# A change to a kernel

A Trainium2 kernel in Tile. Each change is traced through the code before it is run; then its result is given, and at the end why.

## The inputs

From the reference program:

~~~python
D_MODEL = 1024
BATCH = 1
SEQ = 512
DEPTH = 1
MEM_LEN = 256
HD = 64
SB_HEADS = 8
FOX_HEADS = 8
MEM_HEADS = 4
MEM_HD = 128
D_SB = SB_HEADS * HD
D_FOX = FOX_HEADS * HD
D_MEM = MEM_HEADS * MEM_HD
N_BRANCH = 3
D_FF = 4 * D_MODEL
BLOCK_Q = 128
EPS = 1e-6
NEG_INF = -1e30
SPLITS = (D_SB, D_SB, D_SB, D_FOX, D_FOX, D_FOX, FOX_HEADS, D_MEM, N_BRANCH * D_MODEL)
D_IN = sum(SPLITS)
CHUNK = 64
A_HEADS = 8
A_DK = 128
A_DV = 128
A_QK = A_HEADS * A_DK
A_VW = A_HEADS * A_DV
CONV_K = 4
A_CONV_CH = 2 * A_QK + A_VW
B_HEADS = 16
B_DH = 64
B_W = B_HEADS * B_DH
BAND_CHUNKS = 8
BAND_LEN = (BAND_CHUNKS + 1) * CHUNK
MAX_REL = 256
N_REL = (CHUNK - 1) + MAX_REL + 1
M_HEADS = 4
M_DH = D_MODEL // M_HEADS
D_FF_2 = ((8 * D_MODEL + 3 * 256 - 1) // (3 * 256)) * 256
IN_SPLITS = (A_QK, A_QK, A_VW, A_VW, A_HEADS, A_HEADS, B_W, B_W, B_W, D_MODEL, D_MODEL)
N_IN = sum(IN_SPLITS)
_drawn_inputs = setup_inputs
def setup_inputs(seed=0):
    out = dict(first_inputs(seed))
    for name, value in second_inputs(seed + 1).items():
        if name != "x":
            out[name + "_2"] = value
    return out
def setup_inputs(seed=0):
    import zlib
    import numpy as np
    out = dict(_drawn_inputs(seed))
    spreads = {}
    factors = {'g_mix_norm': 5.003,
     'g_mem_norm': 8.0,
     'g_fox_q': 8.0,
     'g_fox_k': 8.0,
     'g_mem_q': 8.0,
     'g_mem_k': 8.0,
     'g_mlp_norm': 3.028,
     'norm_mix_2': 7.69,
     'head_norm_2': 8.0,
     'rel_bias_2': 3.099,
     'norm_xattn_2': 8.0,
     'norm_mem_2': 8.0,
     'norm_ffn_2': 19.347,
     'norm_final_2': 8.059}
    for name, (base, spread) in spreads.items():
        noise = np.random.default_rng([zlib.crc32(name.encode()), seed]).standard_normal(out[name].shape)
        drawn = base * np.exp(spread * noise) if base else spread * noise
        out[name] = __import__('jax').numpy.asarray(drawn.astype(out[name].dtype))
    for name, factor in factors.items():
        out[name] = (out[name] * factor).astype(out[name].dtype)
    return out
~~~

## The kernel

This version passes the check below. Parts that the changes do not touch are left out, as marked.

~~~python
import math
from contextlib import ExitStack, contextmanager
import concourse.bass as bass
import concourse.tile as tile
from concourse import mybir
from concourse.masks import make_identity
F32 = mybir.dt.float32
F32R = mybir.dt.float32r
BF16 = mybir.dt.bfloat16
AF = mybir.ActivationFunctionType
ALU = mybir.AluOpType
AX = mybir.AxisListType
PSUM = bass.MemoryType.PSUM
P = 128
T = 512
D = 1024
EPS = 1e-6
BIG = -float(2.0 ** 100)
class Pair:
    def __init__(self, hi, lo):
        self.hi, self.lo = hi, lo
    def __getitem__(self, idx):
        return Pair(self.hi[idx], self.lo[idx])
class PB:
    def __init__(self, k, nblk, n, name, tag="un"):
        self.n, self.per = n, 2048 // n
        cnt = -(-nblk // self.per)
        self.h = [k.unit(F32R, name + "h", tag) for _ in range(cnt)]
        self.l = [k.unit(F32R, name + "l", tag) for _ in range(cnt)]
    def __getitem__(self, i):
        u, c = i // self.per, (i % self.per) * self.n
        return Pair(self.h[u][:, c:c + self.n], self.l[u][:, c:c + self.n])
    def part(self, c0, nblk, n):
        o = object.__new__(PB)
        o.n, o.per = n, nblk
        o.h, o.l = [self.h[0][:, c0:c0 + nblk * n]], [self.l[0][:, c0:c0 + nblk * n]]
        return o
    def span(self, i, j):
        u, c = i // self.per, (i % self.per) * self.n
        r = lambda t: t[:, c:c + (j - i) * self.n].rearrange("p (a b) -> p a b", b=self.n)
        return Pair(r(self.h[u]), r(self.l[u]))
class K:
    def __init__(self, tc, ctx, A, dbg=None):
        self.tc, self.nc, self.A, self.dbg = tc, tc.nc, A, dbg or {}
        self.uid = 0
        e = ctx.enter_context
        self.const = e(tc.tile_pool(name="const", bufs=1))
        self.wp = e(tc.tile_pool(name="wp", bufs=1))
        self.sm = e(tc.tile_pool(name="sm", bufs=1))
        self.pools, self.cur = {}, "f"
        self.nsp = self.gshare = 0
        self.gd = {}
        self.dp = e(tc.tile_pool(name="dp", bufs=1, space=bass.MemoryType.DRAM))
    NSM = 12
    GSHARE = 2
    ONE = {"un": 10}, {"c": 10, "q": 6, "f": 8}, {"p": 2, "c": 4, "o": 1, "f": 1}
    MIX = {"un": 3}, {"c": 10, "q": 7}, {"p": 2, "c": 2, "o": 1}
    MIX_A = {}, {"v": 6, "n": 3, "f": 12, "d": 4}, {"f": 3}
    MIX_A3 = {"sk": 3}, {"sp": 6, "r": 4, "s": 8, "f": 2}, {"s": 3}
    MIX_B = {"un": 4, "y": 2, "sc": 4}, {"f": 5, "st": 4, "pt": 2, "s": 8, "h": 4}, {"p": 2, "f": 1, "s": 4, "c": 1}
    BAND = 64.0
    CHAIN = 68.0
    AHEAD = 2000
    HEAD = 8.0
    TAIL = {"un": 10}, {"c": 12, "f": 12}, {"p": 2, "c": 3, "f": 3}
    NRAW, NW = 3, 4
    @contextmanager
    def phase(self, units=None, tmp=None, ps=None):
        nm = self.nm
        with self.tc.tile_pool(name=nm("un"), bufs=1) as up, self.tc.tile_pool(name=nm("tmp"), bufs=1) as tp, \
                self.tc.tile_pool(name=nm("psp"), bufs=1, space=PSUM) as pp:
            old = dict(self.pools)
            for kind, pool, d in (("u", up, units), ("t", tp, tmp), ("p", pp, ps)):
                for tag, n in (d or {}).items():
                    self.pools[kind + tag] = (pool, kind + tag, n)
            yield
            self.pools = old
    @contextmanager
    def lane(self, name):
        old, self.cur = self.cur, name
        yield
        self.cur = old
    def weave(self, *streams, rest=None):
        live = [[0.0, lane, g, w] for lane, g, w in streams]
        while any(s[2] is not rest for s in live):
            s = min(live, key=lambda x: x[0])
            with self.lane(s[1]):
                try:
                    s[0] += next(s[2]) / s[3]
                except StopIteration:
                    live.remove(s)
    def drain(self, g):
        for _ in g:
            pass
    def alloc(self, key, shape, dt, name):
        pool, tag, n = self.pools[key]
        return pool.tile(shape, dt, name=self.nm(name), tag=tag, bufs=n)
    def nm(self, s):
        self.uid += 1
        return f"{s}_{self.uid}"
    def unit(self, dt=F32, name="un", tag="un"):
        return self.alloc("u" + tag, [P, 2048], dt, name)
    def t2(self, dt=F32, name="t2", shape=None, lane=None):
        t = self.alloc("t" + (lane or self.cur), [P, 512], dt, name)
        return t if shape is None else self._view(t, shape)
    def small(self, n, name="sm", dt=F32):
        assert n <= 16
        return self.sm.tile([P, 16], dt, name=self.nm(name), tag="sm" + self.cur, bufs=self.NSM)[:, :n]
    def ps(self, shape=None, name="ps"):
        t = self.alloc("p" + self.cur, [P, 512], F32, name)
        return t if shape is None else self._view(t, shape)
    def pp(self, shape=None, name="pp"):
        t = self.alloc("pp", [P, 512], F32, name)
        return t if shape is None else self._view(t, shape)
    def _view(self, t, shape):
        n = 1
        for s in shape:
            n *= s
        v = t[:, :n]
        if len(shape) == 1:
            return v
        names = "abcd"[: len(shape)]
        return v.rearrange("p (" + " ".join(names) + ") -> p " + " ".join(names), **{c: s for c, s in zip(names, shape)})
    def consts(self):
        nc, cp = self.nc, self.const
        self.idf = cp.tile([P, P], F32, name="idf")
        make_identity(nc, self.idf)
        self.idb = cp.tile([P, P], BF16, name="idb")
# ... lines 129 to 131 left out
        self.mask_sb = cp.tile([P, P], BF16, name="mask_sb")
# ... lines 133 to 135 left out
        self.mask_ca = cp.tile([P, P], BF16, name="mask_ca")
# ... lines 137 to 143 left out
        self.ntri = cp.tile([P, P], F32R, name="ntri")
# ... lines 145 to 147 left out
        self.nones = cp.tile([P, P], F32R, name="nones")
        nc.vector.tensor_copy(self.nones, m4)
        self.sel = cp.tile([P, 8], F32R, name="sel")
        self.nsel = cp.tile([P, 8], F32R, name="nsel")
# ... lines 152 to 159 left out
        self.ones = cp.tile([P, 1], F32, name="ones")
        nc.gpsimd.memset(self.ones, 1.0)
        self.half = cp.tile([P, 32], F32, name="half")
        nc.gpsimd.memset(self.half, -0.5)
    def col(self, ap, n, name):
        t = self.const.tile([P, n], F32, name=name)
        self.nc.scalar.dma_start(t, ap.rearrange("(k p) -> p k", p=P))
        return t
    def hi(self, out, in_, scale=1.0, eng="a"):
        if eng == "a":
            self.nc.scalar.activation(out, in_, AF.Copy if isinstance(scale, float) else AF.Identity, scale=scale)
        elif eng == "v":
            if isinstance(scale, float) and scale == 1.0:
                self.nc.vector.tensor_copy(out, in_)
            else:
                self.nc.vector.tensor_scalar(out, in_, scale, None, op0=ALU.mult)
        else:
            self.nc.gpsimd.tensor_copy(out, in_)
    def lo(self, out, in_, hi, scale=1.0, eng="v"):
        if isinstance(scale, float) and scale == 1.0:
            (self.nc.vector if eng == "v" else self.nc.gpsimd).tensor_tensor(out, in_, hi, op=ALU.subtract)
        else:
            self.nc.vector.scalar_tensor_tensor(out, in_, scale, hi, op0=ALU.mult, op1=ALU.subtract)
    def split(self, pair, in_, scale=1.0, eh="a", el="v"):
        self.hi(pair.hi, in_, scale, eh)
        self.lo(pair.lo, in_, pair.hi, scale, el)
    def mm3(self, out, a, b, start=False, stop=False):
        mm = self.nc.tensor.matmul
        mm(out, lhsT=a.hi, rhs=b.hi, start=start, stop=False, skip_group_check=True)
        mm(out, lhsT=a.hi, rhs=b.lo, start=False, stop=False, skip_group_check=True)
        mm(out, lhsT=a.lo, rhs=b.hi, start=False, stop=stop, skip_group_check=True)
    def mm(self, out, lhsT, rhs, start=False, stop=False):
        self.nc.tensor.matmul(out, lhsT=lhsT, rhs=rhs, start=start, stop=stop, skip_group_check=True)
    def table(self, name):
        self.tc.keep_in_program_order(self.nc.scalar.preload_act_table_set(name))
    def wslab(self, w, cols, kc=8):
        nc = self.nc
        tot = sum(n for _, n in cols)
        for k0 in range(0, kc, 4):
            nk = min(4, kc - k0)
            raw = self.wp.tile([P, nk, tot], F32, name=self.nm("raw"), tag="raw", bufs=self.NRAW)
            o = 0
            for c, n in cols:
                nc.sync.dma_start(raw[:, :, o:o + n], w[k0 * P:(k0 + nk) * P, c:c + n].rearrange("(k p) c -> p k c", p=P))
                o += n
            for k in range(0, nk, 2):
                hi = self.wp.tile([P, 2, tot], F32R, name=self.nm("whi"), tag="whi", bufs=self.NW)
                lo = self.wp.tile([P, 2, tot], F32R, name=self.nm("wlo"), tag="wlo", bufs=self.NW)
                self.nsp += 1
                self.split(Pair(hi, lo), raw[:, k:k + 2, :], el="g" if self.nsp % 4 < self.gshare else "v")
                yield k0 + k, 2, Pair(hi, lo)
    def proj_fm(self, w, cols, hT, evac, kc=8, n=T, halves=False):
        tot = sum(m for _, m in cols)
        nb = (tot + P - 1) // P
        pss = [self.pp(name="pf") for _ in range(nb)]
        if halves:
            ws = list(self.wslab(w, cols, kc))
            for h in range(2):
                c = slice(h * n // 2, (h + 1) * n // 2)
                for i in range(nb):
                    for k0, nk, wc in ws:
                        for k in range(nk):
                            kk = k0 + k
                            self.mm3(pss[i][:, c], wc[:, k, i * P:i * P + P], hT[kk][:, c], start=kk == 0 and h == 0, stop=kk == kc - 1)
                    if h:
                        evac(i, pss[i])
            return
        for k0, nk, wc in self.wslab(w, cols, kc):
            for i in range(nb):
                m = min(P, tot - i * P)
                for k in range(nk):
                    kk = k0 + k
                    self.mm3(pss[i][:m, :n], wc[:, k, i * P:i * P + m], hT[kk][:, :n], start=kk == 0, stop=kk == kc - 1)
                if k0 + nk == kc:
                    evac(i, pss[i])
    def proj_nat(self, w, cols, hT, evac, kc=8, nt=4, halves=False):
        banks = [self.pp([2, 256], name="pn") for _ in range(nt // 2)]
        ws = self.wslab(w, cols, kc)
        for ts, ws in [((b, b + 1), list(ws)) for ws in (list(ws),) for b in range(0, nt, 2)] if halves else [(range(nt), ws)]:
            for k0, nk, wc in ws:
                for t in ts:
                    for k in range(nk):
                        kk = k0 + k
                        self.mm3(banks[t // 2][:, t % 2, :], hT[kk][:, t * P:(t + 1) * P], wc[:, k, :],
                                 start=(kk == 0 and t % 2 == 0), stop=kk == kc - 1)
                    if k0 + nk == kc and t % 2:
                        evac(t // 2, banks[t // 2])
    def rstd(self, out, ss, n, scale):
        nc = self.nc
        nc.vector.tensor_scalar(out, ss, scale, EPS, op0=ALU.mult, op1=ALU.add)
        nc.gpsimd.tensor_tensor(out, out, self.half[:, :n], op=ALU.pow)
    def row_rstd(self, xs):
        nc = self.nc
        jk = self.t2(F32, "jk")
        ss = self.small(2, "ss")
        nc.scalar.activation(jk, xs[0], AF.Square, accum_out=ss[:, 0:1])
        nc.scalar.activation(jk, xs[1], AF.Square, accum_out=ss[:, 1:2])
        r = self.small(1, "rs")
        nc.vector.tensor_add(r, ss[:, 0:1], ss[:, 1:2])
        self.rstd(r, r, 1, 1.0 / D)
        return r
    def norm_T(self, xs, g_row, dst, t):
        nc = self.nc
        r = self.row_rstd(xs)
        for hf in range(2):
            xn = self.t2(F32, "xn")
            nc.vector.scalar_tensor_tensor(xn, xs[hf], r, g_row[hf],
                                           op0=ALU.mult, op1=ALU.mult)
            with self.lane("c"):
                tp = self.ps([4, P], name="tp")
            for c in range(4):
                nc.tensor.transpose(tp[:, c, :], xn[:, c * P:(c + 1) * P], self.idf)
            self.split(dst.span(hf * 4, hf * 4 + 4)[:, :, t * P:(t + 1) * P], tp)
    def block1(self):
        nc, A = self.nc, self.A
        x = A["x"][0]
        w_in = A["w_in"][0]
        with self.tc.high_priority():
            xr = self.load_x(x, pieces=2)
            g_row = self.wide("g_mix_norm")
        self.consts()
        hT = self.norm_all(xr, g_row)
# ... lines 282 to 303 left out
        self.mkd, self.mvd = (self.dp.tile([2, P, 2048], F32, name=self.nm("md")) for _ in range(2))
        self.out_add(A["w_out"][0], mg, xr)
        self.dump("x1", xr)
        hT = self.norm_all(xr, "g_mlp_norm")
# ... lines 308 to 311 left out
        hT = self.norm_all(xr, "norm_mix_2")
# ... lines 313 to 316 left out
        self.mTd = self.dp.tile([2, P, 2048], F32, name="mTd")
# ... lines 318 to 320 left out
    def load_x(self, x, tag="un", pieces=1):
        xr = []
        for b in range(2):
            u = self.unit(F32, "xr", tag).rearrange("p (a d) -> p a d", a=2)
            for i in range(0, 2, 2 // pieces):
                a = slice(i, i + 2 // pieces)
                self.nc.sync.dma_start(u[:, a], x[b * 256:(b + 1) * 256, :].rearrange("(b p) d -> p b d", p=P)[:, a])
            xr.append(u)
        return xr
    def spill_x(self, xr):
        xd = self.dp.tile([T, D], F32, name=self.nm("xd"))
        for b in range(2):
            self.nc.sync.dma_start(xd[b * 256:(b + 1) * 256, :].rearrange("(b p) d -> p b d", p=P), xr[b])
        return xd
    def out_add(self, w, src, xr, kc=8, last=True):
        nc = self.nc
        for c in range(0, D, 256):
            def ev(b, ps, c=c):
                dst = xr[b][:, :, c:c + 256]
                nc.vector.tensor_add(dst, dst, ps)
            self.proj_nat(w, [(c, 256)], src, ev, kc, halves=last and c == D - 256)
    def norm_all(self, xr, g):
        g_row = self.wide(g) if isinstance(g, str) else g
        hT = PB(self, 8, T, "hT", "h")
        for t in range(4):
            xt = xr[t // 2][:, t % 2, :]
            self.norm_T([xt[:, 0:512], xt[:, 512:]], g_row, hT, t)
        return hT
    def mlp1(self, hT, xr):
        nc, A = self.nc, self.A
        up, dn = A["w_ff_up"][0], A["w_ff_down"][0]
        for g in range(4):
            U = PB(self, 8, T, "U")
            for sl in range(4):
                def ev(i, ps, sl=sl):
                    r = self.t2(name="relu")
                    nc.scalar.activation(r, ps, AF.Relu)
                    nc.vector.scalar_tensor_tensor(r, ps, 0.0, r, op0=ALU.max, op1=ALU.mult)
                    self.split(U[2 * sl + i], r)
                self.proj_fm(up, [(g * D + sl * 256, 256)], hT, ev, halves=g + sl == 0)
            self.out_add(dn[g * D:(g + 1) * D, :], U, xr, last=g == 3)
    def branch(self, *a, **kw):
        self.drain(self.branch_steps(*a, **kw))
    def branch_steps(self, w_in, gcol, w, O, kc, hT, merged, first=False, mg=None, ahead=1):
        nc = self.nc
        pend = []
        def gates(c):
            gt = []
            def ev(i, ps):
                g = self.t2(name="gate")
                nc.scalar.activation(g, ps, AF.Tanh, scale=0.5)
                gt.append(g)
            self.proj_fm(w_in, [(gcol + c, 256)], hT, ev)
            pend.append(gt)
        todo = list(range(0, D, 256))
        for _ in range(ahead):
# ... lines 377 to 383 left out
            def ev2(i, ps, c=c):
                m = merged[c // P + i]
                if first:
                    nc.vector.scalar_tensor_tensor(m, gt[i], 1.0, ps, op0=ALU.add, op1=ALU.mult)
                    return
                nc.vector.scalar_tensor_tensor(gt[i], gt[i], 1.0, ps, op0=ALU.add, op1=ALU.mult)
                nc.gpsimd.tensor_tensor(m, m, gt[i], op=ALU.add)
                if mg is not None:
                    self.split(mg[c // P + i], m, 0.5)
            self.proj_fm(w, [(c, 256)], O, ev2, kc=kc)
            yield 10.0
    def fmap(self, name, tag="un"):
        mu = [self.unit(F32, name, tag) for _ in range(2)]
        return [mu[i // 4][:, (i % 4) * T:(i % 4 + 1) * T] for i in range(8)]
    def qk_nat(self, w, c0, hT, dst, gcol, dh, nt=4):
        nc = self.nc
        ng = 256 // dh
        for sl in range(2):
# ... lines 402 to 418 left out
    def gain_col(self, ap, n, name, mult=None):
        t = self.const.tile([P, 1], F32, name=name)
        for r in range(0, P, n):
            self.nc.scalar.dma_start(t[r:r + n, :], ap.rearrange("o n -> n o"))
        if mult is not None:
            self.nc.vector.tensor_scalar(t, t, mult, None, op0=ALU.mult)
        return t
    TRI = {0: (0, 0), 1: (1, 0), 3: (1, 384), 2: (2, 0)}
    def causal_steps(self, scores, V, vcols, dest, biases=None):
# ... lines 428 to 431 left out
        st = [self.small(12, "st") for _ in range(2)]
# ... lines 433 to 460 left out
        for a in range(2):
            O = self.ps_o()
            for bank in ((0,), (1, 3), (2,)):
# ... lines 464 to 469 left out
                PT = Pair(self.t2(F32R, "pth")[:, :wid], self.t2(F32R, "ptl")[:, :wid])
# ... lines 471 to 475 left out
    def ps_o(self):
        return self.alloc("po", [P, 512], F32, "o")
    def score_pair(self, zs, q, k, i, first):
        n = (i + 1) * P
        for x, y in (("hi", "hi"), ("hi", "lo"), ("lo", "hi")):
            for a, z in enumerate(zs):
                r = slice(64 * a, 64 * a + 64)
                self.mm(z, getattr(q, x)[r, i * P:n], getattr(k, y)[r, :n], start=first)
            first = False
    def forgetting(self, hT):
        nc, A = self.nc, self.A
        w_in = A["w_in"][0]
        V = self.heads_v(w_in, 2560, hT)
# ... lines 489 to 493 left out
        for p in range(4):
            def scores(i, zs, first, p=p):
                n = (i + 1) * P
                self.score_pair(zs, q[p], k[p], i, first)
                for a, z in enumerate(zs):
                    h, f = 2 * p + a, slice(64 * a, 64 * a + 40)
                    self.mm(z, self.Fst[f, i * P:n], self.sel[f, h:h + 1].to_broadcast([40, n]))
                    self.mm(z, self.nsel[f, h:h + 1].to_broadcast([40, P]), self.Fst[f, :n])
                    self.mm(z[:, i * P:], self.idb, self.mask_ca)
# ... lines 503 to 505 left out
    def mem_head(self, qs, ks, scale, V, vcols, dests):
        nc = self.nc
        st = self.small(12, "st")
# ... lines 509 to 526 left out
        PT = []
# ... lines 528 to 534 left out
        for c0, dest in zip(vcols, dests):
            O = self.ps(name="o")
# ... lines 537 to 539 left out
    def _flat(self, x):
        return x.rearrange("p a b -> p (a b)")
    def mem_norm(self, mem, g):
        g_row = self.wide(g)
        mT = PB(self, 8, 256, "mT")
        for t in range(2):
            xs = [self.t2(name="ms") for _ in range(2)]
            for hf in range(2):
                self.nc.sync.dma_start(xs[hf], mem[t * P:(t + 1) * P, hf * 512:(hf + 1) * 512])
            self.norm_T(xs, g_row, mT, t)
        return mT
    def memory(self, hT):
        A = self.A
        w_in, wkv = A["w_in"][0], A["w_mem_kv"][0]
        gq = self.gain_col(A["g_mem_q"], 128, "gmq")
        gk = self.gain_col(A["g_mem_k"], 128, "gmk")
# ... lines 556 to 559 left out
        for sl in range(2):
            def ev(b, ps, sl=sl):
                self.split(mv.span(0, 2)[:, :, sl * 256:(sl + 1) * 256], ps)
            self.proj_nat(wkv, [(512 + sl * 256, 256)], mT, ev, nt=2)
        q = PB(self, 4, T, "mq")
        self.qk_nat(w_in, 3080, hT, q, gq, 128)
        with self.lane("c"):
            for h in range(4):
                self.mem_head([q[h]], [mk[h]], 128 ** -0.5, mv, [h * P], [q[h]])
        return q
    def mix2(self, hT):
        A = self.A
        w_in = A["w_in_2"][0]
        self.od = self.dp.tile([4, P, 8, P], F32, name="od")
        self.obd = self.dp.tile([2, 8, P, T], F32, name="obd")
        self.spill()
        self.gshare = self.GSHARE
        with self.phase(*self.MIX):
            band = self.band(hT)
            with self.phase(*self.MIX_A):
                for half in range(2):
                    self.weave(("f", self.prep(half, hT), 86.0), ("c", band, self.BAND), rest=band)
            with self.phase(*self.MIX_A3):
                self.weave(("s", self.solve(), 95.0), ("c", band, 230.0 - 2 * self.BAND), ("f", self.fill_z(hT), 80.0))
        self.gshare = 0
        with self.phase(*self.MIX_B):
            O_b = self.load_ob()
            self.dump("ob", O_b)
            y = self.fmap("y", "y")
            ga = self.gates(w_in, 7184, hT)
            O_a = []
            self.weave(("s", self.chain_a(O_a), self.CHAIN), ("f", self.fill_b(ga, O_b, y), 80.0))
            O_a, = O_a
            if "uo" in self.dbg:
                self.nc.gpsimd.dma_start(self.dbg["uo"], self.od)
            self.dump("oa", O_a)
            yg = PB(self, 8, T, "yg")
            self.drain(self.gated(A["w_a_out_2"][0], O_a, 7184, y, mg=yg))
            xr = self.load_x(self.xd, "y")
            mT = PB(self, 8, 256, "mT", "sc")
            for l in range(2):
                self.nc.sync.dma_start((mT.h, mT.l)[l][0].bitcast(F32), self.mTd[l])
            self.out_add(A["w_o_2"][0], yg, xr)
            self.dump("x3", xr)
            self.xd = self.spill_x(xr)
            hT = self.norm_all(xr, "norm_xattn_2")
            self.mem_values(mT, (512, 768))
            return hT
    def fill_z(self, hT):
        yield from self.silu_z(hT)
        yield from self.gates(self.A["w_in_2"][0], 8208, hT)
    def fill_b(self, ga, O_b, y):
        yield from ga
        yield from self.gated(self.A["w_b_out_2"][0], O_b, 8208, y, first=True)
    def chain_a(self, out):
        yield from self.scan()
        O = PB(self, 8, T, "oa", "sc")
        out.append(O)
        with self.lane("h"):
            self.head_norm(1)
        yield self.HEAD
        yield from self.finish_a(O)
    def gates(self, w_in, gcol, hT):
        gd = self.gd[gcol] = self.dp.tile([8, P, T], F32, name=self.nm("gd"))
        for sl in range(4):
            def ev(i, ps, sl=sl):
                g = self.t2(name="gate")
                self.nc.scalar.activation(g, ps, AF.Tanh, scale=0.5)
                self.nc.sync.dma_start(gd[2 * sl + i], g)
            self.proj_fm(w_in, [(gcol + sl * 256, 256)], hT, ev)
            yield 10.0
    def gated(self, w, O, gcol, merged, first=False, mg=None):
        nc = self.nc
        for sl in range(4):
            gt = [self.t2(name="gate") for _ in range(2)]
            for i in range(2):
                nc.sync.dma_start(gt[i], self.gd[gcol][2 * sl + i])
            def ev(i, ps, sl=sl, gt=gt):
                m = merged[2 * sl + i]
                if first:
                    nc.vector.scalar_tensor_tensor(m, gt[i], 1.0, ps, op0=ALU.add, op1=ALU.mult)
                    return
                nc.vector.scalar_tensor_tensor(gt[i], gt[i], 1.0, ps, op0=ALU.add, op1=ALU.mult)
                nc.gpsimd.tensor_tensor(m, m, gt[i], op=ALU.add)
                self.split(mg[2 * sl + i], m, 0.5)
            self.proj_fm(w, [(sl * 256, 256)], O, ev)
            yield 10.0
    def tail2(self, hT, out):
        A = self.A
        xr = self.load_x(self.xd)
        O = self.xattn(hT)
        self.out_add(A["w_mo_2"][0], O, xr)
        self.dump("x4", xr)
        hT = self.norm_all(xr, "norm_ffn_2")
        self.mlp2(hT, xr)
        self.final(xr, out)
    def load_ob(self):
        O_b = PB(self, 8, T, "ob")
        for l, us in ((0, O_b.h), (1, O_b.l)):
            for i, u in enumerate(us):
                self.nc.sync.dma_start(u.bitcast(F32).rearrange("p (a b) -> p a b", b=T), self.obd[l, 4 * i:4 * i + 4].rearrange("a p b -> p a b"))
        return O_b
    def masks2(self):
        nc, cp = self.nc, self.const
# ... lines 664 to 668 left out
        self.mL, self.mP = cp.tile([P, 64], F32, name="mL"), cp.tile([P, 64], F32, name="mP")
# ... lines 670 to 673 left out
        self.mD = cp.tile([P, 4, 32], F32, name="mD")
        nc.gpsimd.memset(self.mD, 0.0)
        self.mO = cp.tile([P, 4, 32], F32, name="mO")
# ... lines 677 to 684 left out
        tp = self.ps(name="cwt")
        nc.tensor.transpose(tp[:, :P], cw[:, :P], self.idf)
        self.cw = cp.tile([P, 96], F32, name="cwc")
        nc.vector.tensor_copy(self.cw, tp[:, :96])
    def rel_table(self):
# ... lines 690 to 697 left out
        rd = self.dp.tile([16, 640], F32, name="revd")
        nc.sync.dma_start(rd, rev)
        self.rev = self.dp.tile([16, P, 640], F32, name="revs")
        for h in range(0, 16, 4):
            nc.scalar.dma_start(self.rev[h:h + 4], rd[h:h + 4].unsqueeze(1).to_broadcast([4, P, 640]))
    def gates2_load(self):
        nc, A = self.nc, self.A
        w_in = A["w_in_2"][0]
# ... lines 706 to 709 left out
        W = Pair(*(self.t2(F32R, "wabs")[:, :320].rearrange("p (k c) -> p k c", c=40) for _ in range(2)))
        self.split(W, wf)
        self.al = al = self.const.tile([8, 2], F32, name="al")
# ... lines 713 to 715 left out
    def gates2(self, hT, W):
# ... lines 717 to 723 left out
        be = pk[32:40]
        nc.scalar.activation(be, ps[32:40, :], AF.Tanh, scale=0.5)
        nc.vector.tensor_scalar(be, be, 0.5, 0.5, op0=ALU.mult, op1=ALU.add)
# ... lines 727 to 737 left out
        G = pk[0:8]
# ... lines 739 to 754 left out
        self.E = cp.tile([P, 8, 8], F32, name="E")
# ... lines 756 to 759 left out
        self.tok = cp.tile([P, 4, 96], F32, name="tok")
# ... lines 761 to 767 left out
    def conv_silu2(self, ps, blk, out=None):
        nc = self.nc
        w = lambda tap: self.cw[:, tap * 24 + blk:tap * 24 + blk + 1]
        x, y = self.t2(name="cx", lane="v"), self.t2(name="cy", lane="v")
        nc.scalar.activation(x, ps, AF.Copy)
        nc.scalar.activation(y, x, AF.Identity, scale=w(3))
        for d in (1, 2, 3):
            nc.vector.scalar_tensor_tensor(y[:, d:], x[:, :T - d], w(3 - d), y[:, d:], op0=ALU.mult, op1=ALU.add)
        nc.scalar.activation(x, y, AF.Tanh, scale=0.5)
        out = x if out is None else out
        nc.vector.scalar_tensor_tensor(out, x, 1.0, y, op0=ALU.add, op1=ALU.mult)
        return out
# ... lines 780 to 797 left out
    def tr4(self, src, name="t4"):
        tp = self.ps([4, P], name=name)
        for t in range(4):
            self.nc.tensor.transpose(tp[:, t, :], src[:, t * P:(t + 1) * P], self.idf)
        return tp
    def bc(self, x, n=P):
        return x.unsqueeze(2).to_broadcast([P, 4, n])
    def spill(self):
        dt = lambda shape, name: self.dp.tile(shape, F32, name=self.nm(name))
        self.L, self.l32 = dt([4, 8, 4, 32, 32], "dnl"), dt([P, 8, P], "dnl32")
        self.Td = [dt([4, 8, 4, 32, 32], "dnt") for _ in range(2)]
        self.rhs = [dt([P, 2, T], "dnr") for _ in range(8)]
        self.wq, self.ku, self.pt = dt([P, 2, 4, 8, 2, 64], "dnwq"), dt([P, 4, 2, 2, 4, P], "dnku"), dt([P, 4, 2, 4, 64], "dnpt")
        self.rq = self.const.tile([P, 4, 8], F32, name="rq")
    def rows_u(self, i):
        return slice(64 - 64 * i, 128 - 64 * i)
    def prep(self, half, hT):
        nc, A = self.nc, self.A
        w_in = A["w_in_2"][0]
        b4 = lambda t: t.rearrange("p (a b) -> p a b", b=P)
        ur = self.rows_u(half)
        for hp in range(2):
            for hh in (2 * hp, 2 * hp + 1):
# ... lines 821 to 823 left out
                def ev(i, ps, h=h, hh=hh, kq=kq, eg=eg):
# ... lines 825 to 839 left out
                    r, jk = self.small(4, "l2"), self.sm.tile([P, P], F32, name=self.nm("jk"), tag="jk", bufs=2)
# ... lines 841 to 858 left out
            def ev(i, ps, hp=hp):
                h = half * 4 + 2 * hp + i
                s = self.conv_silu2(ps, 16 + h)
                tp = self.tr4(s)
                n = self.t2(name="vb")
                nc.vector.tensor_tensor(b4(n), tp, self.bc(self.hb[:, :, h]), op=ALU.mult)
                nc.sync.dma_start(self.rhs[h][:, 0, :], n)
# ... lines 866 to 884 left out
    def solve(self):
# ... lines 886 to 889 left out
        X = wk[:, 1024:2048].rearrange("p (m i) -> p m i", i=32)
# ... lines 891 to 902 left out
        nc.vector.tensor_copy(wk[:, 0:1024].rearrange("p (i m) -> p i m", m=32), X.rearrange("p m i -> p i m"))
        tf = self.unit(F32, "tf", "sk").rearrange("p (k x) -> p k x", k=2)
        for k in range(2):
            nc.sync.dma_start(self.Td[k].rearrange("b h t c j -> (b h t) (c j)"), wk[:, 1024 - k * 1024:2048 - k * 1024])
            for b in range(4):
                nc.sync.dma_start(tf[32 * b:32 * b + 32, k].rearrange("p (a c) -> p a c", c=32),
                                  self.Td[k][b].rearrange("h t r c -> r (h t) c"))
        v4 = lambda x: x.rearrange("p (t b c) -> p t b c", b=4, c=32)
        def spread(src, m, name, eng):
            out = self.t2(name=name, lane="sp")
            eng.tensor_tensor(v4(out), src.rearrange("p (t c) -> p t c", c=32).unsqueeze(2).to_broadcast([P, 4, 4, 32]),
                              m.unsqueeze(1).to_broadcast([P, 4, 4, 32]), op=ALU.mult)
            return out
        sl = [slice(t * P, t * P + P) for t in range(4)]
        def product(a, b, name):
            ps = self.ps(name=name)
            for t in range(4):
                self.mm(ps[:, sl[t]], a[:, sl[t]], b[:, sl[t]], start=t == 0)
            return ps, self.t2(name=name)
        for h in range(8):
            half, hh = h // 4, h % 4
            vb, kb = self.t2(name="vb", lane="r"), self.t2(name="kb", lane="r")
            for l, x in ((0, vb), (1, kb)):
                nc.sync.dma_start(x, self.rhs[h][:, l, :])
# ... lines 927 to 938 left out
            for e in range(2):
                nc.sync.dma_start(self.ku[self.rows_u(half), :, e, 1, hh, :], u[64 * e:64 * e + 64].rearrange("p (t c) -> p t c", t=4))
            ps, w = product(kb, TT, "w")
            nc.vector.tensor_scalar(w, ps, -1.0, None, op0=ALU.mult)
            nc.sync.dma_start(self.wq[:, half, hh, :, 1 - half, :], w.rearrange("p (n c) -> p n c", c=64))
            yield 2.0
    def scan(self):
        nc = self.nc
        S = [None, None]
        for t in range(4):
            wq, ku = self.unit(F32, "wq", "sc"), self.unit(F32, "ku", "sc")
            pt = self.t2(name="pt", shape=[2, 4, 64], lane="pt")
            nc.sync.dma_start(wq.rearrange("p (i x) -> p i x", x=256), self.wq[:, :, :, 2 * t:2 * t + 2].rearrange("p i h e a c -> p (i h) (e a c)"))
            wq = wq.rearrange("p (i h e c) -> p i h e c", i=2, h=4, e=2)
            nc.sync.dma_start(ku, self.ku[:, t].rearrange("p e k h c -> p (e k h c)"))
            nc.sync.dma_start(pt.rearrange("p e h c -> p (e h c)"), self.pt[:, t].rearrange("p e h c -> p (e h c)"))
            ku = ku.rearrange("p (e k h c) -> p e k h c", e=2, k=2, h=4)
            for e in range(2):
                for i in range(2):
                    with self.tc.high_priority(self.AHEAD):
                        S[i] = self.scan_step(i, t, e, wq[:, i, :, e], ku[:, e], pt[:, e], S[i])
                yield 6.0
            if t == 2:
                with self.lane("h"):
                    self.head_norm(0)
    def scan_step(self, i, t, e, wq, ku, pt, S):
        nc = self.nc
        n = 2 * t + e
        ur, orr = self.rows_u(i), self.rows_u(1 - i)
        wqs = self.ps([4, P], name="wqs")
        U = ku[ur, 1]
        if n:
            for hh in range(4):
                self.mm(wqs[:, hh, :], wq[:, hh], S[:, hh, :], start=hh == 0)
            U2 = self.t2(name="U", shape=[4, P])[ur]
            nc.vector.tensor_tensor(U2, wqs[ur], U, op=ALU.add)
            U = U2
        if n < 7:
            ks = self.ps([4, P], name="ks")
            for hh in range(4):
                self.mm(ks[:, hh, :], ku[ur, 0, hh, :], U[:, hh, :], start=hh == 0)
            S2 = self.t2(name="S", shape=[4, P], lane="st")
            if n == 0:
                nc.vector.tensor_copy(S2, ks)
            else:
                nc.gpsimd.tensor_tensor(S2, S, self.E[:, i * 4:i * 4 + 4, n].unsqueeze(2).to_broadcast([P, 4, P]), op=ALU.mult)
                nc.vector.tensor_tensor(S2, S2, ks, op=ALU.add)
            S = S2
        for hh in range(4):
            self.mm(wqs[orr, hh, :], pt[ur, hh, :], U[:, hh, :], start=n == 0 and hh == 0)
        o = self.t2(name="o", shape=[4, P])[orr]
        nc.scalar.activation(o, wqs[orr], AF.Copy)
        nc.sync.dma_start(self.od[t, 64 * e:64 * e + 64, i * 4:i * 4 + 4, :], o)
        return S
    def silu_z(self, hT):
        self.zd = self.dp.tile([8, P, T], F32, name="zd")
        for sl in range(4):
            def ev(b, ps, sl=sl):
                z = self.t2(name="zt")
                self.nc.scalar.activation(z, ps.rearrange("p a b -> p (a b)"), AF.Silu)
                self.nc.sync.dma_start(self.zd[2 * sl + b], z)
            self.proj_nat(self.A["w_in_2"][0], [(3 * D + sl * 256, 256)], hT, ev)
            yield 10.0
    def head_norm(self, b):
        nc = self.nc
        if b == 0:
            self.zt = self.fmap("zt")
        v = lambda x: x.rearrange("p (t h c) -> p t h c", t=2, h=2)
        a3 = lambda x: x.rearrange("p (a c) -> p a c", c=P)
        for sl in range(4):
            z = self.zt[4 * b + sl]
            nc.sync.dma_start(z, self.zd[2 * sl + b])
            sq, o = self.t2(name="osq"), self.t2(name="ol")
            nc.sync.dma_start(v(o), self.od[2 * b:2 * b + 2, :, 2 * sl:2 * sl + 2, :].rearrange("t p h c -> p t h c"))
            ss = self.small(4, "oss")
            nc.scalar.activation(sq, o, AF.Square)
            nc.vector.tensor_reduce(ss, a3(sq), axis=AX.X, op=ALU.add)
            rq, s4 = self.rq[:, 2 * b:2 * b + 2, 2 * sl:2 * sl + 2], ss.rearrange("p (t h) -> p t h", t=2)
            nc.vector.tensor_tensor(s4, s4, rq, op=ALU.mult)
            nc.vector.tensor_tensor(s4, s4, rq, op=ALU.mult)
            self.rstd(ss, ss, 4, 0.25 / P / P)
            nc.vector.scalar_tensor_tensor(s4, s4, 0.5 * P ** -0.5, rq, op0=ALU.mult, op1=ALU.mult)
            nc.vector.tensor_tensor(a3(o), a3(o), self.bc(ss), op=ALU.mult)
            nc.vector.tensor_tensor(z, o, z, op=ALU.mult)
    def finish_a(self, O):
        hn = self.gain_col(self.A["head_norm_2"], 128, "hn")
        for b in range(2):
            for sl in range(4):
                o = self.zt[4 * b + sl].rearrange("p (t h c) -> p t h c", t=2, h=2)
                tr = self.ps([2, 2, P], name="tr")
                for h in range(2):
                    for t in range(2):
                        self.nc.tensor.transpose(tr[:, h, t, :], o[:, t, h, :], self.idf)
                self.split(O.span(2 * sl, 2 * sl + 2)[:, :, 2 * b * P:(2 * b + 2) * P], tr.rearrange("p h t c -> p h (t c)"), hn)
            yield 2.0
    def band(self, hT):
        for g in range(4):
            yield from self.band4(g, hT)
    def band4(self, g, hT):
        nc = self.nc
        w_in = self.A["w_in_2"][0]
        u = self.unit(F32R, "bv")
        V = [Pair(u[:, j * 256:(j + 1) * 256], u[:, 1024 + j * 256:1280 + j * 256]) for j in range(4)]
        def ev(b, ps):
            w = lambda x: x.rearrange("p (a b) -> p a b", b=256)
            self.split(Pair(w(u[:, b * 512:(b + 1) * 512]), w(u[:, 1024 + b * 512:1536 + b * 512])), ps)
        self.proj_nat(w_in, [(6160 + g * 256, 256)], hT, ev)
        yield 10.0
        for p in (2 * g, 2 * g + 1):
            u = self.unit(F32R, "bqk")
            q, k = (Pair(u[:, c:c + 512], u[:, c + 512:c + 1024]) for c in (0, 1024))
            def ev(i, ps, q=q, k=k):
                self.split((q, k)[i], ps, -0.125 if i == 0 else 1.0)
            self.proj_fm(w_in, [(4112 + p * P, P), (5136 + p * P, P)], hT, ev)
            yield 10.0
            G = []
# ... lines 1055 to 1060 left out
            O = Pair(self.t2(F32R, "obh"), self.t2(F32R, "obl"))
# ... lines 1062 to 1065 left out
    def mem_keys(self, mT, cs):
        for c in cs:
            t = []
            def ev(i, ps, t=t):
                if not t:
                    t.append(Pair(self.t2(F32R, "mkh"), self.t2(F32R, "mkl")))
                self.split(t[0][:, i * 256:(i + 1) * 256], ps[:, :256])
            self.proj_fm(self.A["w_mkv_2"][0], [(c, 256)], mT, ev, n=256)
            for l, x in ((0, t[0].hi), (1, t[0].lo)):
                self.nc.sync.dma_start(self.mkd[l, :, 2 * c:2 * c + 512], x.bitcast(F32))
    def mem_values(self, mT, cs):
        for c in cs:
            def ev(b, ps, c=c):
                t = Pair(self.t2(F32R, "mvh", [2, 256]), self.t2(F32R, "mvl", [2, 256]))
                self.split(t, ps)
                for l, x in ((0, t.hi), (1, t.lo)):
                    self.nc.sync.dma_start(self.mvd[l].rearrange("p (b c) -> p b c", b=2)[:, :, c:c + 256], x.bitcast(F32))
            self.proj_nat(self.A["w_mkv_2"][0], [(D + c, 256)], mT, ev, nt=2)
    def xattn(self, hT):
        nc, A = self.nc, self.A
# ... lines 1086 to 1090 left out
        def head(h):
            with self.lane("cf"[h % 2]):
                self.mem_head([q[2 * h], q[2 * h + 1]], [mk[2 * h], mk[2 * h + 1]], 1.0, mv,
                              [256 * h, 256 * h + P], [q[2 * h], q[2 * h + 1]])
        for h in range(4):
            def ev(i, ps, h=h):
                self.split(q[2 * h + i], ps, 0.0625)
# ... lines 1098 to 1102 left out
    def mlp2(self, hT, xr):
        nc, A = self.nc, self.A
        wgu, wd = A["w_gate_up_2"][0], A["w_down_2"][0]
        for g0, ng in ((0, 8), (8, 8), (16, 6)):
            U = PB(self, ng, T, "U2")
            for c in range(ng):
                st = {}
                def ev(i, ps, c=c, st=st):
                    if i == 0:
                        st[0] = s = self.t2(name="silu")
                        nc.scalar.activation(s, ps, AF.Silu)
                    else:
                        s = st[0]
                        nc.vector.tensor_tensor(s, s, ps, op=ALU.mult)
                        self.split(U[c], s)
                self.proj_fm(wgu, [((g0 + c) * P, P), (2816 + (g0 + c) * P, P)], hT, ev, halves=g0 + c == 0)
            self.out_add(wd[g0 * P:(g0 + ng) * P, :], U, xr, kc=ng, last=g0 == 16)
    def final(self, xr, out):
        nc = self.nc
        g_row = self.wide("norm_final_2")
        for t in range(4):
            xt = xr[t // 2][:, t % 2, :]
            r = self.row_rstd([xt[:, 0:512], xt[:, 512:]])
            for hf in range(2):
                y = self.t2(name="y")
                nc.vector.scalar_tensor_tensor(y, xt[:, hf * 512:(hf + 1) * 512], r, g_row[hf], op0=ALU.mult, op1=ALU.mult)
                nc.sync.dma_start(out[0, t * P:(t + 1) * P, hf * 512:(hf + 1) * 512], y)
    def wide(self, name):
        ap = self.A[name]
        ts = [self.t2(name="gr") for _ in range(2)]
        for hf in range(2):
            self.nc.scalar.dma_start(ts[hf], bass.AP(tensor=ap.tensor, offset=ap.offset + hf * 512, ap=[[0, P], [1, 512]]))
        return ts
    def forget(self, hT):
        nc, A = self.nc, self.A
        w_in = A["w_in"][0]
# ... lines 1139 to 1141 left out
        W = Pair(wh, wl)
        self.split(W, wf)
        bf = self.const.tile([8, 1], F32, name="bf")
# ... lines 1145 to 1155 left out
        F = self.t2(name="F")[:8]
        nc.vector.tensor_tensor_scan(F, a, z, 0.0, op0=ALU.mult, op1=ALU.add)
        self.Fst = self.const.tile([P, T], F32R, name="Fst")
# ... lines 1159 to 1165 left out
    def heads_v(self, w, c0, hT):
        V = PB(self, 4, 512, "V")
        for sl in range(2):
            def ev(b, ps, sl=sl):
                self.split(V.span(2 * b, 2 * b + 2)[:, :, sl * 256:(sl + 1) * 256], ps)
            self.proj_nat(w, [(c0 + sl * 256, 256)], hT, ev)
        return V
    def stick_breaking(self, hT):
        nc, A = self.nc, self.A
        w_in = A["w_in"][0]
        V = self.heads_v(w_in, 1024, hT)
        q, k = PB(self, 4, T, "q"), PB(self, 4, T, "k")
        for p in range(4):
            def ev(i, ps, p=p):
                self.split((q, k)[i][p], ps, 0.125 if i == 0 else 1.0)
# ... lines 1181 to 1185 left out
    def sb_head(self, h, q, k, V):
# ... lines 1187 to 1189 left out
        R = [self.ps(name="z0"), self.ps(name="z1"), self.ps(name="z2")]
# ... lines 1191 to 1210 left out
        O = self.ps(name="sbo")
# ... lines 1212 to 1246 left out
def kern(tc, A, out, dbg=None):
    with ExitStack() as ctx:
        k = K(tc, ctx, A, dbg)
        with k.phase({"h": 4}):
            with k.phase(*k.ONE):
                hT = k.block1()
            hT = k.mix2(hT)
            with k.phase(*k.TAIL):
                k.tail2(hT, out)
_OUT = ((1, T, D), "float32")
def kernel(**inputs):
# ... lines 1258 to 1261 left out
    arrays, A = {}, {}
    for name, value in inputs.items():
        a = _np.ascontiguousarray(value)
        arrays[f"in_{name}_dram"] = a
        A[name] = nc.dram_tensor(f"in_{name}_dram", a.shape, mybir.dt.from_np(a.dtype), kind="ExternalInput").ap()
    out = nc.dram_tensor("out_0_dram", _OUT[0], mybir.dt.from_np(_np.dtype(_OUT[1])), kind="ExternalOutput").ap()
# ... lines 1268 to 1272 left out
~~~

## The check

Each version is built for the chip and then run in the instruction-level simulator with its race detector on. The run must end, and the outputs must be finite and agree with the reference within bounds. A version can fail by a data race, a semaphore race, a deadlock, NaN or inf, wrong values, a read of memory that it has not written, or a refusal by the build. The simulator fills memory that was never written with NaN and refuses most reads of bytes that still belong to an earlier tile. Tile gives a tile its slot at its first write; tiles of one tag take their slots in the order in which the code first writes them, while other ready work may be reordered; a deadlock over slots is found when the kernel is built.

## Change 1, to the kernel above

~~~diff
--- before.py
+++ after.py
@@ -208,7 +208,9 @@
                 self.nsp += 1
                 self.split(Pair(hi, lo), raw[:, k:k + 2, :], el="g" if self.nsp % 4 < self.gshare else "v")
                 yield k0 + k, 2, Pair(hi, lo)
-    def proj_fm(self, w, cols, hT, evac, kc=8, n=T, halves=False):
+    def proj_fm(self, *a, **kw):
+        self.drain(self.proj_fm_steps(*a, **kw))
+    def proj_fm_steps(self, w, cols, hT, evac, kc=8, n=T, halves=False):
         tot = sum(m for _, m in cols)
         nb = (tot + P - 1) // P
         pss = [self.pp(name="pf") for _ in range(nb)]
@@ -232,6 +234,7 @@
                     self.mm3(pss[i][:m, :n], wc[:, k, i * P:i * P + m], hT[kk][:, :n], start=kk == 0, stop=kk == kc - 1)
                 if k0 + nk == kc:
                     evac(i, pss[i])
+            yield 1.25 * nk
     def proj_nat(self, w, cols, hT, evac, kc=8, nt=4, halves=False):
         banks = [self.pp([2, 256], name="pn") for _ in range(nt // 2)]
         ws = self.wslab(w, cols, kc)
@@ -588,7 +591,8 @@
             y = self.fmap("y", "y")
             ga = self.gates(w_in, 7184, hT)
             O_a = []
-            self.weave(("s", self.chain_a(O_a), self.CHAIN), ("f", self.fill_b(ga, O_b, y), 80.0))
+            with self.tc.manual_schedule(engines={self.nc.tensor.engine}):
+                self.weave(("s", self.chain_a(O_a), self.CHAIN), ("f", self.fill_b(ga, O_b, y), 80.0))
             O_a, = O_a
             if "uo" in self.dbg:
                 self.nc.gpsimd.dma_start(self.dbg["uo"], self.od)
@@ -612,7 +616,11 @@
         yield from ga
         yield from self.gated(self.A["w_b_out_2"][0], O_b, 8208, y, first=True)
     def chain_a(self, out):
-        yield from self.scan()
+        for n, c in enumerate(self.scan()):
+            yield c
+            if n == 25:
+                with self.lane("h"):
+                    self.head_norm(0)
         O = PB(self, 8, T, "oa", "sc")
         out.append(O)
         with self.lane("h"):
@@ -626,8 +634,7 @@
                 g = self.t2(name="gate")
                 self.nc.scalar.activation(g, ps, AF.Tanh, scale=0.5)
                 self.nc.sync.dma_start(gd[2 * sl + i], g)
-            self.proj_fm(w_in, [(gcol + sl * 256, 256)], hT, ev)
-            yield 10.0
+            yield from self.proj_fm_steps(w_in, [(gcol + sl * 256, 256)], hT, ev)
     def gated(self, w, O, gcol, merged, first=False, mg=None):
         nc = self.nc
         for sl in range(4):
@@ -642,8 +649,7 @@
                 nc.vector.scalar_tensor_tensor(gt[i], gt[i], 1.0, ps, op0=ALU.add, op1=ALU.mult)
                 nc.gpsimd.tensor_tensor(m, m, gt[i], op=ALU.add)
                 self.split(mg[2 * sl + i], m, 0.5)
-            self.proj_fm(w, [(sl * 256, 256)], O, ev)
-            yield 10.0
+            yield from self.proj_fm_steps(w, [(sl * 256, 256)], O, ev)
     def tail2(self, hT, out):
         A = self.A
         xr = self.load_x(self.xd)
@@ -944,27 +950,32 @@
             yield 2.0
     def scan(self):
         nc = self.nc
-        S = [None, None]
-        for t in range(4):
-            wq, ku = self.unit(F32, "wq", "sc"), self.unit(F32, "ku", "sc")
-            pt = self.t2(name="pt", shape=[2, 4, 64], lane="pt")
-            nc.sync.dma_start(wq.rearrange("p (i x) -> p i x", x=256), self.wq[:, :, :, 2 * t:2 * t + 2].rearrange("p i h e a c -> p (i h) (e a c)"))
-            wq = wq.rearrange("p (i h e c) -> p i h e c", i=2, h=4, e=2)
-            nc.sync.dma_start(ku, self.ku[:, t].rearrange("p e k h c -> p (e k h c)"))
-            nc.sync.dma_start(pt.rearrange("p e h c -> p (e h c)"), self.pt[:, t].rearrange("p e h c -> p (e h c)"))
-            ku = ku.rearrange("p (e k h c) -> p e k h c", e=2, k=2, h=4)
-            for e in range(2):
-                for i in range(2):
-                    with self.tc.high_priority(self.AHEAD):
-                        S[i] = self.scan_step(i, t, e, wq[:, i, :, e], ku[:, e], pt[:, e], S[i])
-                yield 6.0
-            if t == 2:
-                with self.lane("h"):
-                    self.head_norm(0)
-    def scan_step(self, i, t, e, wq, ku, pt, S):
-        nc = self.nc
-        n = 2 * t + e
-        ur, orr = self.rows_u(i), self.rows_u(1 - i)
+        S, st = [None, None], [None, None]
+        for n in range(8):
+            t, e = n // 2, n % 2
+            if e == 0:
+                wq, ku = self.unit(F32, "wq", "sc"), self.unit(F32, "ku", "sc")
+                pt = self.t2(name="pt", shape=[2, 4, 64], lane="pt")
+                nc.sync.dma_start(wq.rearrange("p (i x) -> p i x", x=256), self.wq[:, :, :, 2 * t:2 * t + 2].rearrange("p i h e a c -> p (i h) (e a c)"))
+                wq = wq.rearrange("p (i h e c) -> p i h e c", i=2, h=4, e=2)
+                nc.sync.dma_start(ku, self.ku[:, t].rearrange("p e k h c -> p (e k h c)"))
+                nc.sync.dma_start(pt.rearrange("p e h c -> p (e h c)"), self.pt[:, t].rearrange("p e h c -> p (e h c)"))
+                ku = ku.rearrange("p (e k h c) -> p e k h c", e=2, k=2, h=4)
+            new = lambda i: self.scan_u(i, n, wq[:, i, :, e], ku[:, e], pt[:, e], S[i])
+            st[0] = new(0)
+            yield 1.0
+            if n:
+                S[1] = self.scan_s(1, n - 1, S[1], *st[1])
+                yield 2.0
+            S[0] = self.scan_s(0, n, S[0], *st[0])
+            yield 2.0
+            st[1] = new(1)
+            yield 1.0
+        self.scan_s(1, 7, S[1], *st[1])
+        yield 1.0
+    def scan_u(self, i, n, wq, ku, pt, S):
+        nc = self.nc
+        ur = self.rows_u(i)
         wqs = self.ps([4, P], name="wqs")
         U = ku[ur, 1]
         if n:
@@ -973,6 +984,10 @@
             U2 = self.t2(name="U", shape=[4, P])[ur]
             nc.vector.tensor_tensor(U2, wqs[ur], U, op=ALU.add)
             U = U2
+        return wqs, U, ku, pt
+    def scan_s(self, i, n, S, wqs, U, ku, pt):
+        nc = self.nc
+        ur, orr = self.rows_u(i), self.rows_u(1 - i)
         if n < 7:
             ks = self.ps([4, P], name="ks")
             for hh in range(4):
@@ -988,7 +1003,7 @@
             self.mm(wqs[orr, hh, :], pt[ur, hh, :], U[:, hh, :], start=n == 0 and hh == 0)
         o = self.t2(name="o", shape=[4, P])[orr]
         nc.scalar.activation(o, wqs[orr], AF.Copy)
-        nc.sync.dma_start(self.od[t, 64 * e:64 * e + 64, i * 4:i * 4 + 4, :], o)
+        nc.sync.dma_start(self.od[n // 2, 64 * (n % 2):64 * (n % 2) + 64, i * 4:i * 4 + 4, :], o)
         return S
     def silu_z(self, hT):
         self.zd = self.dp.tile([8, P, T], F32, name="zd")
~~~

### Trace

1. The diff, hunk by hunk.
 - `proj_fm` becomes a draining wrapper over the generator `proj_fm_steps`. It touches the two "pp" banks and the weight tiles "raw", "whi", "wlo".
 - A `yield 1.25 * nk` follows each two-block weight group.
 - `mix2` wraps the third weave in `manual_schedule(engines={self.nc.tensor.engine})`.
 - `chain_a` calls `head_norm(0)` at scan yield index 25. This touches the "un" units of `zt`, "h" tiles, `od` and `zd`.
 - `gates` and `gated` yield from `proj_fm_steps` instead of yielding 10.0 once.
 - `scan` is split into `scan_u` and `scan_s`, with the two halves skewed. This touches PSUM tag "s" (4), SBUF "s" (8), "st" (4), "sc" (4) and "pt" (2). `high_priority(self.AHEAD)` goes.
 - The `od` index is now written as `n // 2` and `64 * (n % 2)`.

2. Generator semantics of `proj_fm_steps`. The `halves` path ends in `return` without a yield, which ends the generator cleanly, and `drain` runs it whole. For kc=8, `wslab` yields k0 = 0, 2, 4, 6 with nk=2, so there are four yields of 2.5 per slab. The evacuation at `k0 + nk == kc` comes before the last yield. In `gated`, `ev` binds `sl` and `gt` by default arguments; in `gates`, it binds `sl`. Being suspended mid-slab changes no captured value.

3. Accumulation groups under interleaving. Between two yields of a slab, the scan writes its own "s" banks and the slab holds the two "pp" banks. The PSUM page of the Trainium skill says a starting matmul clears bits over its own 2 KiB bank in the quadrants written. These are different tiles in different banks, so neither clears the other's sums. This closes.

4. Scan data for the first trips.
 - n=0: `new(0)` emits no matmul and `U = ku[ur, 1]`. `scan_s(0,0)` writes `ks`, copies it to S[0], then writes `wqs[orr]` with start at hh=0. `new(1)` also emits no matmul.
 - n=1: `new(0)` reads S[0] with chunk 1. `scan_s(1, 0, S[1], *st[1])` uses the stored `ku` and `pt` of chunk 0, then `scan_s(0,1)`, then `new(1)` with the S[1] just made.

 The lambda reads `n`, `wq`, `ku`, `S` when called within the same trip, so it binds the right values. The last trip, n=7, runs `scan_s(1,6)`, `scan_s(0,7)`, `new(1)`, and after the loop `scan_s(1,7)`. Every chunk is handled once per half.

5. PSUM "s" with four slots. First-write order in the steady state is w0(n), k1(n-1), k0(n), w1(n), and then the same again. For the fifth tile, w0(n+1), w0(n)'s `o` copy was emitted in `scan_s(0,n)`, earlier. For w1(n+1), w1(n) was read out in `scan_s(1,n)` in the same trip but ahead of `new(1)`. No PE wait points forward.

6. Units "wq" and "ku" on tag "sc" with four slots. At even n=2t, new ones are allocated while `st[1]` still holds the `ku` of t-1, so at most two pairs are live. The pair for t+1 replaces t-1, whose last reader is `scan_s(1, 2t-1)` in trip 2t, emitted earlier. "pt" with two slots follows the same pattern. This closes.

7. When does `head_norm(0)` run, and are its rows of `od` written? Trip 0 yields three times (indices 0 to 2) and trip k≥1 takes indices 3+4(k-1) onward, four each. Trip 6 holds 23 to 26, so index 25 follows `scan_s(0,6)`. `od[0:2]` needs chunks 0 to 3 of both halves, and `scan_s(1,3)` ran in trip 4. The read comes after its writers in the code, and Tile tracks the DRAM tile. No unwritten read here.

8. Which slots does `zt` take? `self.zt = self.fmap("zt")` uses the default tag "un", which gives two units. `MIX_B` gives `"un": 4`. `load_ob` builds `PB(self, 8, T, "ob")`: n=512 gives per=4, so two `h` and two `l` units, filling all four slots first. `y` and `oa` use other tags. So `zt` unit 0 cannot be first written until one O_b unit is released, and O_b is read by every slab of `gated(... "w_b_out_2" ...)`: `hT[kk]` for kk 0 to 7 in all four slabs. Units h0 and l0 are last read in the last slab at k0=2, and h1 and l1 at k0=6. The question is whether a PE instruction that needs `zt` precedes those reads in PE order.

9. The weave by hand. Stream "f" yields 2.5 a step, 16 steps for `ga` and 16 for `gated`, with weight 80, so 0.03125 a step. The last slab is steps 29 to 32, and k0=2 of it is step 30. Stream "s" totals 4 (trip 0) + 7×6 + 1 = 47 for the scan, then `yield self.HEAD` makes 55, and 55/68 = 0.8088. `weave` then advances "f" until it is at or above this: 26 steps, 0.8125. At that point "s" is the minimum and `finish_a` emits its transposes for b=0.

10. Order on the tensor engine. The b=0 transposes read `self.zt[0..3]`, which is `zt` unit 0. They are emitted after "f" step 26, which is `gated` step 10 of 16. Steps 27 to 32 still have to read O_b, and the release of h0 or l0 needs step 30. Even b=1 follows at 57/68 = 0.838, after step 27 only (0.84375).

11. Was this harmless before? The weave order was the same kind of order, but the tensor engine's ready matmuls of `gated` could be placed ahead of transposes waiting on `zt`. The new `manual_schedule` names the tensor engine, and the interleaving is rewritten by hand around it, so its evident effect is to fix that engine to code order. Then the transposes wait for `zt` unit 0. Its first write (`nc.sync.dma_start(z, self.zd[2 * sl + b])`) waits for a "un" slot, the slot waits for "f" step 30, and step 30 sits behind the transposes on the tensor engine. That is a cycle.

12. Can another slot break it? O_b units have no other end of life than their last reader, and all four are read in the last slab. `zt` shares the tag and has no alternative pool. The lines of `mix2` are all printed, so no unseen reader or pool enters. The cycle stands.

13. Remaining place: accumulation in `wqs`. For n>0, `wq[:, hh]` writes 128 rows with start at hh=0, and `pt` adds on `orr` later. The DVE read of `wqs[ur]` lies between them and Tile orders the same-bank pair. Values hold.

14. Weighing. The skewed scan, slots and indices close. The slot cycle of steps 8 to 11 follows on every schedule that keeps the tensor engine in code order, and it is met when the kernel is built. The one reliance is that `manual_schedule` keeps that order. The forecast is a deadlock over the "un" slots between `zt` and O_b.

Verdict before the run: it deadlocks (chance of passing: 10 in 100).

### Result

The version deadlocked.

~~~text
DeadlockException: Deadlock detected!
Tile pn_2513_14503 (needed by I-14511, InstMatmult from kernel.py::188) is waiting for a slot of tag 'pp' of pool 'psp_1664' (bufs=2); all of that tag's slots are held by pf_2460_14298, pf_2461_14299.
Tile whi_2529_14639 (needed by I-14641, InstActivation from kernel.py::170) is waiting for a slot of tag 'whi' of pool 'wp' (bufs=4); all of that tag's slots are held by whi_2516_14507, whi_2518_14535, whi_2521_14565, whi_2523_14593.
Tile raw_2565_14793 (needed by I-14794, InstDMACopy from kernel.py::203) is waiting for a slot of tag 'raw' of pool 'wp' (bufs=3); all of that tag's slots are held by raw_2504_14472, raw_2539_14680, raw_2560_14758.
If the tiles on a line above must be live at the same time, raise bufs= for their tag or give some of them another tag.
  line 1283, in kernel: with tile.TileContext(nc, schedule_with_timeline_sim=True) as tc:
~~~

## Trying a fix

The trace predicted another cycle. Here `pn_2513` wants a `pp` bank; `pf_2460` and `pf_2461` hold both. `whi_2529` waits on 2516, 2518, 2521 and 2523, weights of the `proj_nat` slab. `raw_2565` is a follow-on wait. `gates` is also called by `fill_z`, woven with `band`: the new `yield from self.proj_fm_steps` suspends it mid-slab with both banks held. `band4` then emits a whole `proj_nat`, whose four `whi` tiles wait for its banks, while the gate slab needs `whi_2529` to finish. `fill_z` must pass on whole slabs only; `fill_b`, whose partner takes no `pp`, keeps the fine steps. Steps 8 to 11 describe a further cycle, over `un`, later in the code: `finish_a` needs a `HEAD` that puts it after step 30.

~~~diff
--- before.py
+++ after.py
@@ -62,5 +62,5 @@
     CHAIN = 68.0
     AHEAD = 2000
-    HEAD = 8.0
+    HEAD = 18.0
     TAIL = {"un": 10}, {"c": 12, "f": 12}, {"p": 2, "c": 3, "f": 3}
     NRAW, NW = 3, 4
@@ -612,5 +612,7 @@
     def fill_z(self, hT):
         yield from self.silu_z(hT)
-        yield from self.gates(self.A["w_in_2"][0], 8208, hT)
+        for n, c in enumerate(self.gates(self.A["w_in_2"][0], 8208, hT)):
+            if n % 4 == 3:
+                yield 4 * c
     def fill_b(self, ga, O_b, y):
         yield from ga
~~~

`fill_z` again yields 10.0 after each finished slab, so no gate slab holds `pp` across a `band` step. With `HEAD` at 18, the chain stands at 65/68 = 0.956, so the first `finish_a` transposes follow fill step 31; step 30 has then made the last reads of h0 and l0, enough for both `zt` units. No tile or byte is added. The risk is another order cycle under `manual_schedule`, whose exact rules are not printed. Chance of passing: 82 in 100.

The patched version passed the check.

The run confirms that the patched version, which was not run on a chip, no longer deadlocks. The `fill_z` hunk cures the fault: no gate slab keeps `pp` banks across a switch to `band`. It gives up the fine steps in that weave only. The `HEAD` hunk was not tested alone, so it is not proven that it was needed; it moves the `finish_a` transposes, in code order, from after fill steps 26 and 27 to after fill steps 31 and 32.

## Why change 1 failed

The deciding rule is in the check's text: tiles of one tag are first written in code order. A slab suspended with its `pp` banks held therefore cannot take a later weight tile once another stream's slab, emitted in between, fills all `NW` = 4 `whi` slots and waits for those banks.

Before the change `proj_fm` ran its whole slab ahead of `yield 10.0`, so no bank was held across a switch. `fill_b` may yield mid-slab, since no printed line of the scan stream takes `pp`.

On a chip. The build stops while the instructions are being ordered, so no program exists and nothing reaches a chip.

The trace in hindsight. The trace forecast the right outcome by a wrong cause: its steps 11, 12 and 14 blame the "un" slots, while the message names `pp`, `whi` and `raw`.

Step 3 is where it was missed. "Between two yields of a slab, the scan writes its own "s" banks" is true of `MIX_B` only; in `MIX_A3` one of the other streams is `band`, which also takes the two `pp` banks. For the same reason the "slots" that step 14 counts as closed do not all close.

Step 11 rests on a reading of `manual_schedule` that no printed line settles. Its "un" cycle is neither shown nor excluded: the message does not name it, and the patched version keeps `manual_schedule` but also moves `finish_a` later. The counts of steps 7 and 9 hold.

To carry over. When a generator that ran whole is made to yield while it holds slots, check every weave that uses it, not only the one the change aims at, for another stream that takes slots of the same tags and cannot free them before the generator resumes.
